# A change to a kernel

A Trainium2 kernel in raw Bass. Each change is traced through the code before it is run; then its result is given, and at the end why.

## The inputs

From the reference program:

~~~python
D_MODEL = 1024
BATCH = 1
SEQ = 256
DEPTH = 2
DEC_BATCH = 8
DEC_SEQ = 4
PAST_LEN = 2048
PAGE_SIZE = 128
MIX_WIDTH = D_MODEL
CONV_WIDTH = MIX_WIDTH // 2
CONV_K = 3
DN_HEADS = 4
DN_HEAD_DIM = (MIX_WIDTH - CONV_WIDTH) // DN_HEADS
DN_WIDTH = DN_HEADS * DN_HEAD_DIM
DN_CONV_K = 4
DN_CHUNK = 64
D_FF = 2816
N_EXPERTS = 8
TOP_K = 2
D_EXPERT = D_FF // 2
N_DENSE = (DEPTH + 1) // 2
N_MOE = DEPTH // 2
DEEPNORM_ALPHA = (2.0 * DEPTH) ** 0.25
DEEPNORM_BETA = (8.0 * DEPTH) ** -0.25
LN_EPS = 1e-5
RMS_EPS = 1e-6
OFF_CB = 0
OFF_CC = OFF_CB + CONV_WIDTH
OFF_CH = OFF_CC + CONV_WIDTH
OFF_QKV = OFF_CH + CONV_WIDTH
OFF_Z = OFF_QKV + 3 * DN_WIDTH
OFF_BETA = OFF_Z + DN_WIDTH
OFF_A = OFF_BETA + DN_HEADS
P_TOTAL = OFF_A + DN_HEADS
kernel_name = 'hymba_conv_gdn_deepnorm_adaln_step'
F32 = jnp.float32
_drawn_inputs = setup_inputs
def setup_inputs(seed: int = 0) -> dict:
    key = jax.random.key(seed)
    ks = jax.random.split(key, 32)
    nrm = jax.random.normal
    d = D_MODEL
    dt = jnp.exp(jax.random.uniform(ks[10], (DEPTH, DN_HEADS), F32, np.log(1e-3), np.log(1e-1)))
    return {
        'x_prompt': nrm(ks[0], (BATCH, SEQ, d), F32),
        'x_sample': nrm(ks[1], (DEC_BATCH, DEC_SEQ, d), F32),
        'state_conv': nrm(ks[2], (DEPTH, DEC_BATCH, CONV_K - 1, CONV_WIDTH), F32),
        'state_dn_conv': nrm(ks[3], (DEPTH, DEC_BATCH, DN_CONV_K - 1, 3 * DN_WIDTH), F32),
        'state_dn': 0.1 * nrm(ks[4], (DEPTH, DEC_BATCH, DN_HEADS, DN_HEAD_DIM, DN_HEAD_DIM), F32),
        'c_prompt': nrm(ks[5], (BATCH, d), F32),
        'c_sample': nrm(ks[6], (DEC_BATCH, d), F32),
        'w_in': nrm(ks[7], (DEPTH, d, P_TOTAL), F32) * d ** -0.5,
        'conv_w': nrm(ks[8], (DEPTH, CONV_K, CONV_WIDTH), F32) * CONV_K ** -0.5,
        'dn_conv_w': nrm(ks[9], (DEPTH, DN_CONV_K, 3 * DN_WIDTH), F32) * DN_CONV_K ** -0.5,
        'a_log': jnp.log(jax.random.uniform(ks[11], (DEPTH, DN_HEADS), F32, 1.0, 16.0)),
        'dt_bias': dt + jnp.log(-jnp.expm1(-dt)),
        'dn_norm_w': 1.0 + 0.02 * nrm(ks[12], (DEPTH, DN_HEAD_DIM), F32),
        'w_out': nrm(ks[13], (DEPTH, MIX_WIDTH, d), F32) * MIX_WIDTH ** -0.5 * DEEPNORM_BETA,
        'w_ada': nrm(ks[14], (DEPTH, d, 6 * d), F32) * d ** -0.5 * 0.2,
        'b_ada': 0.02 * nrm(ks[15], (DEPTH, 6 * d), F32),
        'ln_g': 1.0 + 0.02 * nrm(ks[16], (DEPTH, 2, d), F32),
        'ln_b': 0.02 * nrm(ks[17], (DEPTH, 2, d), F32),
        'w_ff_gate': nrm(ks[18], (N_DENSE, d, D_FF), F32) * d ** -0.5,
        'w_ff_up': nrm(ks[19], (N_DENSE, d, D_FF), F32) * d ** -0.5,
        'w_ff_down': nrm(ks[20], (N_DENSE, D_FF, d), F32) * D_FF ** -0.5 * DEEPNORM_BETA,
        'w_router': nrm(ks[21], (N_MOE, d, N_EXPERTS), F32) * d ** -0.5,
        'b_router': 0.01 * nrm(ks[22], (N_MOE, N_EXPERTS), F32),
        'w_exp_gate': nrm(ks[23], (N_MOE, N_EXPERTS, d, D_EXPERT), F32) * d ** -0.5,
        'w_exp_up': nrm(ks[24], (N_MOE, N_EXPERTS, d, D_EXPERT), F32) * d ** -0.5,
        'w_exp_down': nrm(ks[25], (N_MOE, N_EXPERTS, D_EXPERT, d), F32) * D_EXPERT ** -0.5 * DEEPNORM_BETA,
    }
def setup_inputs(seed=0):
    import zlib
    import numpy as np
    out = dict(_drawn_inputs(seed))
    spreads = {}
    factors = {'dn_norm_w': 7.359, 'b_router': 4.078}
    for name, (base, spread) in spreads.items():
        noise = np.random.default_rng([zlib.crc32(name.encode()), seed]).standard_normal(out[name].shape)
        drawn = base * np.exp(spread * noise) if base else spread * noise
        out[name] = jnp.asarray(drawn.astype(out[name].dtype))
    for name, factor in factors.items():
        out[name] = (out[name] * factor).astype(out[name].dtype)
    return out
~~~

## The kernel

This version passes the check below. Parts that the changes do not touch are left out, as marked.

~~~python
from contextlib import ExitStack
import concourse.bass as bass
from concourse import mybir
F32 = mybir.dt.float32
F32R = mybir.dt.float32r
ALU = mybir.AluOpType
ACT = mybir.ActivationFunctionType
AX_X = mybir.AxisListType.X
P = 128
D = 1024
KT = D // P
NP_ = 256
NSEQ = 8
NT = 4
NS = NSEQ * NT
N = NP_ + NS
DEPTH = 2
CW = 512
CT = CW // P
H = 4
QT = 3 * H
CK, DK = 3, 4
CE = NP_ + CK - 1 + NSEQ * (NT + CK - 1)
DE = NP_ + DK - 1 + NSEQ * (NT + DK - 1)
DS0 = NP_ + DK - 1
CS0 = NP_ + CK - 1
PTOT = 3592
FF = 2816
FT = FF // P
NE = 8
DX = FF // 2
XT = DX // P
QTR = KT // 2
ALPHA = (2.0 * DEPTH) ** 0.25
LN_EPS = 1e-5
RMS_EPS = 1e-6
NU = 9
DEC = 8
C1U = [1, 3, 5, 7, 8]
BLK = 2048
RAW = 6
SPLIT = 2
W_IN = [('k', 8), ('k', 9), ('q', 6), ('q', 7), ('v', 10), ('v', 11),
        ('z', 12), ('z', 13), ('c', 2), ('h', 4), ('c', 3), ('h', 5), ('b', 0), ('b', 1)]
ADA_CB = 6 * D // 512
LEVELS = [2, 4, 8, 16, 32, 64]
W_HI = [0, 1, 2, 4, 5, 6, 7, 3]
W_LOW = [0, 1, 4, 5, 6, 7, 2, 3]
GRP = {'A': (2, 3, [0, 1, 2, 3]), 'B': (6, 7, [4, 5, 6, 7])}
UNIT = 32
MOVING = 2 * N // UNIT - 1
NSLOT = (NE + MOVING) * UNIT
TT = 96
NTT = N // TT
SETS = 7
PER = P // UNIT
assert NE + MOVING == PER * (SETS - 1) + 1
WIDTH = [512, 512, 384]
RING = 3
XS = [(kind, c, k) for c in range(len(WIDTH)) for kind in ('gate', 'up') for k in range(KT)]
XS += [('down', h, k) for h in range(2) for k in range(XT)]
NX = len(XS)
# ... lines 63 to 72 stand in the diff
    return [j for j in range(MOVING) if j not in act_copies(s) + pool_copies(s)]
def width(s):
    return WIDTH[XS[s][1]] if XS[s][0] != 'down' else 512
def set_of(j):
    return NE // PER + j // PER
def order(s):
    return [0, 1, 6, 2, 3, 4, 5] if s == NX - 1 else list(range(SETS))
def set_done(s, t):
# ... lines 81 to 95 stand in the diff
EARLY = 3
ACT_UG = [0, 1, 2, 3, 4, 6, 8, 10, 12, 14]
DVE_UG = [5, 7, 9, 11, 13, 15]
WIDE = (512, 512, P)
ROUTER_PE = ("logits_made", "logits_turned", "placed")
ROUTER_DVE = ("logits_shifted", "sel_made")
FIRST3 = (7, 0)
def paired(l, c):
    return (l, c // 4) == (0, 0)
def ada_ends(l, c):
    return c % 2 == 1 if paired(l, c) else c % 4 == 3
def steps_of():
    s = [('start',), ('params',)]
    ada = [(l, c) for l in range(DEPTH) for c in range(ADA_CB)]
    last = []
    def more_ada(n=1):
        for _ in range(n):
            if ada:
                a = ada.pop(0)
                if last:
                    s.append(('adaT', *last.pop()))
                s.append(('ada', *a))
                if ada_ends(*a):
                    last.append(a)
    def flush():
        if last:
            s.append(('adaT', *last.pop()))
    def tile(l, m, t):
        s.append(('pt', l, m, t))
    for l in range(DEPTH):
        if l == 0:
            more_ada(2)
            flush()
            s.append(('u', 0, -1))
            more_ada()
            s.append(('st_in', 0))
            more_ada()
            flush()
        fill = [(m, t) for m in range(6, 14) for t in range(2)]
        def filler(n=1):
            for _ in range(n):
                ahead = fill[1:2] if fill[0] < (8, 0) else fill[1:3] if fill[0] == (8, 0) else fill[2:3]
                s.extend(('ts', l, *x) for x in ahead if fill[0] >= FIRST3)
                tile(l, *fill.pop(0))
        def cv(g, h):
            s.append(('cv', l, g, h))
        def solve(k, lev):
            s.append((k, l, lev, 'A'))
            s.append((k, l, lev, 'B'))
            if lev == 2:
                s.append((k, l, lev, 'C'))
        def step(k, lev, half):
            s.append((k, l, lev, half))
        def one(*names):
# ... lines 150 to 346 left out
        elif s[0] in ('pt', 'wo') and s[3] == 0:
# ... lines 348 to 368 left out
NORM_DVE = ("sum", "sum_squares", "uab", "mean", "centre0", "centre1", "var", "centre2",
# ... lines 370 to 397 left out
LOADS = []
# ... lines 399 to 410 left out
def slot_freed(slot):
    kind, v = LOADS[max(x for x in range(len(LOADS)) if x % RAW == slot)]
    if kind == 'lo':
        return lo_of(v)
    return ("bank_full1", v) if kind == 'tile' else ("ada_used", v + 1)
# ... lines 416 to 427 left out
def program(nc, ins, outs, steps=None):
    steps = STEPS if steps is None else steps
    with ExitStack() as ctx:
# ... lines 431 to 433 left out
        def S(name):
            if name not in sems:
                sems[name] = ctx.enter_context(nc.semaphore(name))
            return sems[name]
# ... lines 438 to 595 left out
        SGX = nc.alloc_sbuf_tensor_at("SGX", [P, SETS - 1, 512], F32, offset=uh_at)
# ... lines 597 to 602 left out
        OH = at_m("OH", 2 * NTT * D, [TT, NTT, NSLOT + P - UNIT], F32R)
        HX = at_m("HX", 0, [P, XT * NSLOT])
        o = max(XT * NSLOT, 2 * NTT * D + NTT * (NSLOT + P - UNIT))
        CPU = at_m("CPU", o, [P, 512]); o += 512
        UG = at_m("UG", o, [P, KT, NSLOT])
        YH = at_m("YH", o, [P, SETS, 512], F32R)
        YL = at_m("YL", o + SETS * 512, [P, SETS, 512], F32R); o += 2 * SETS * 512
        assert KT * NSLOT <= 2 * SETS * 512
        ST = at_m("ST", o, [P, SETS, N], F32R); o += SETS * N
        GLB = at_m("GLB", o, [P, 2, D]); o += 2 * D
        ZT = at_m("ZT", o, [P, 512]); o += 512 + 224
        XAL = at_m("XAL", o, [P, 2, KT])
        BS = at_m("BS", o, [P, 3, 2, 6]); o += 40
        MV = at_m("MV", o, [P, 3, 2]); o += 8
        RS = at_m("RS", o, [P, 3]); o += 8
        GSL = at_m("GSL", o, [P, SETS]); o += 8
        OWN = at_m("OWN", o, [P, SETS]); o += 8
        MASK4 = at_m("MASK4", o, [P, PER]); o += 8
        M2 = at_m("M2", o, [TT, NTT, 3]); o += 16
        G3 = at_m("G3", o, [P, SETS, 3]); o += 24
        GQ = at_m("GQ", o, [P, SETS, 6 * NTT]); o += 6 * NTT * SETS + 2
        o = max(o, (221280 - mask_at) // 4)
        GLQ = at_m("GLQ", o, [P, 2, 2 * P])
        IOTA = at_m("IOTA", o, [TT, NSLOT]); o += NSLOT
        IDX = at_m("IDX", o, [P, NE]); o += NE
        PR = at_m("PR", o, [TT, NTT, NE]); o += NTT * NE
        EQ = at_m("EQ", o, [TT, NTT, NE]); o += NTT * NE
        SELP = at_m("SELP", o, [TT, 2 * NTT + 1, NE]); o += (2 * NTT + 1) * NE
        SEL = SELP[:, NTT:2 * NTT, :]
        SE = at_m("SE", o, [TT, 2, NTT, NE]); o += 2 * NTT * NE
        SLOT = at_m("SLOT", o, [TT, NTT, NE]); o += NTT * NE
        OVER = at_m("OVER", o, [TT, NTT, NE]); o += NTT * NE
        SAME = at_m("SAME", o, [P, UNIT])
        PICK = at_m("PICK", o, [TT, 2, NTT, NE]); o += 2 * NTT * NE
        S12 = at_m("S12", o, [TT, 2 * NTT]); o += 8
        G12 = at_m("G12", o, [TT, 2 * NTT]); o += 8
        RED = at_m("RED", o, [TT, 8]); o += 8
        FOURTH = at_m("FOURTH", o, [P, PER, UNIT])
        BEFORE = at_m("BEFORE", o, [TT, NE, NE]); o += NE * NE
        TMP8 = at_m("TMP8", o, [TT, NE, NE]); o += NE * NE
        UNITS = at_m("UNITS", o, [TT, NE]); o += NE
        AHEAD = at_m("AHEAD", o, [TT, NE]); o += NE
        ENDS = at_m("ENDS", o, [TT, NE]); o += NE
        SHIFT = at_m("SHIFT", o, [TT, NE]); o += NE
        FIRST = at_m("FIRST", o, [TT, NE]); o += NE
        BEYOND = at_m("BEYOND", o, [TT, NE]); o += NE
        TMPX = at_m("TMPX", o, [TT, MOVING, NE]); o += MOVING * NE
        XIDF = at_m("XIDF", o, [TT, MOVING]); o += MOVING + 7
        IDM = at_m("IDM", o, [TT, NTT, TT + 6], F32R); o += NTT * (TT + 6) + 6
        GSEQ = at_m("GSEQ", o, [P, KT, NS]); o += KT * NS
        XID = at_m("XID", o, [TT, MOVING], mybir.dt.int32); o += MOVING + 7
        block = ctx.enter_context(nc.Block())
        def weights(s, j):
            if j < NE:
                return XW[:, s % RING, j, 0:width(s)]
# ... lines 658 to 665 stand in the diff
        def x_loaded(engine, s, half):
            engine.wait_ge(S(f"x_full{(2 * s + half) % RAW}"), 16 * (s // RING + 1))
        def ug_read(engine, v):
            if v in ACT_UG:
                engine.wait_ge(S("ug_read_act"), ACT_UG.index(v) + 1)
            else:
                engine.wait_ge(S("ug_read_dve"), DVE_UG.index(v) + 1)
        def walk(fn):
            fills = [0] * 8
            for i, s in enumerate(steps):
                fn(s, i, list(fills))
                for b, n in banks_of(s).items():
                    fills[b] += n
        def w_src(s):
            l, m = s[1], s[2]
            if s[0] == 'pt':
                c = W_IN[m][1] * 256
                return ins['w_in'][l, :, c:c + 256].rearrange("(k p) n -> p k n", p=P)
            return ins['w_out'][l, :, m * 256:m * 256 + 256].rearrange("(k p) n -> p k n", p=P)
        @block.sync
        def _(sp):
            owner = []
            def freed_by(kind):
                k, v = kind
                if k == 'lo':
                    return lo_of(v)
                return ("bank_full1", v) if k == 'tile' else ("ada_used", v + 1)
            def load(dst_cols, src, kind):
                n = len(owner)
                if n >= RAW:
                    name, v = freed_by(owner[n - RAW])
                    sp.wait_ge(S(name), v)
                sp.dma_start(dst_cols, src).then_inc(S(f"raw_full{n % RAW}"), 16)
                owner.append(kind)
            def step(s, i, base):
                n, m, a = POS[i]
                k = s[0]
                l = s[1] if len(s) > 1 else 0
                if k == 'start':
                    for c in range(3):
                        rows = min(P, N - c * P)
                        src = ins['x_prompt'][0, c * P:(c + 1) * P, :] if c < 2 else \
                            ins['x_sample'].rearrange("s t d -> (s t) d")
                        sp.dma_start(XIN[0:rows, c, :], src).then_inc(S("x_loaded"), 16)
                    sp.dma_start(CIN[0:1, :], ins['c_prompt']).then_inc(S("c_loaded"), 16)
                    sp.dma_start(CIN[1:9, :], ins['c_sample']).then_inc(S("c_loaded"), 16)
                    sp.wait_ge(S("pin_cleared"), 1)
                    for dst, src in (
                            (PIN[0:96, 0, :], ins['b_ada'].rearrange("l (j p) -> (l j) p", p=P)),
                            (PIN[0:32, 1, :], ins['ln_g'].rearrange("l i (j p) -> (l i j) p", p=P)),
                            (PIN[32:64, 1, :], ins['ln_b'].rearrange("l i (j p) -> (l i j) p", p=P)),
                            (PIN[64:66, 1, :], ins['dn_norm_w']),
                            (PIN[96:120, 1, :], ins['conv_w'].rearrange("l k (j p) -> (l k j) p", p=P)),
                            (PIN[0:96, 2, :], ins['dn_conv_w'].rearrange("l k (j p) -> (l k j) p", p=P))):
                        sp.dma_start(dst, src).then_inc(S("p_loaded"), 16)
                    sp.dma_start(ROW[0:1, 0:8], ins['dt_bias'].rearrange("(o l) h -> o (l h)", o=1)).then_inc(S("p_loaded"), 16)
                    sp.dma_start(ROW[0:1, 8:16], ins['a_log'].rearrange("(o l) h -> o (l h)", o=1)).then_inc(S("p_loaded"), 16)
                    with nc.allow_non_contiguous_dma("eight columns of w_in"):
# ... lines 724 to 775 left out
                elif k == 'moe':
                    w_of = {'gate': ins['w_exp_gate'], 'up': ins['w_exp_up'], 'down': ins['w_exp_down']}
                    for s_, (kind, c, k_) in enumerate(XS):
                        for half in range(2):
# ... lines 780 to 788 left out
                            src = w_of[kind][0, PER * half:PER * half + PER, k_ * P:k_ * P + P, 512 * c:512 * c + width(s_)]
                            sp.dma_start(XW[:, s_ % RING, PER * half:PER * half + PER, 0:width(s_)],
# ... lines 791 to 794 left out
                        if s_ in (RING + 1, RING + 2):
                            src = ins[('ln_g', 'ln_b')[s_ - RING - 1]][l, 1:2, :].rearrange("o (h q j) -> q o h j", h=2, q=PER)
                            for q in range(PER):
                                sp.dma_start(GLQ[UNIT * q:UNIT * q + UNIT, s_ - RING - 1, :].rearrange("p (h j) -> p h j", h=2),
                                             src[q].broadcast_to([UNIT, 2, P])).then_inc(S("p_loaded"), 16)
                    sp.wait_ge(S("y_done"), 3)
                    dst = outs[1].rearrange("s t (h q j) -> q (s t) h j", h=2, q=PER)
                    for q in range(PER):
                        sp.dma_start(dst[q], ZO[UNIT * q:UNIT * q + UNIT, 2, 0:2 * P].rearrange("p (h j) -> p h j", h=2)).then_inc(
                            S("y2_stored"), 16)
                    sp.wait_ge(S("y2_stored"), 16 * PER)
            walk(step)
        @block.gpsimd
        def _(pool):
# ... lines 809 to 880 left out
            unit = {j: pool.value_load(XID[0:1, j:j + 1], min_val=0, max_val=NE - 1) for j in POOL_MORE}
# ... lines 882 to 891 left out
        def _(pe):
# ... lines 893 to 952 left out
            def step(s, i, base):
# ... lines 954 to 1155 left out
                elif k == 'X':
# ... lines 1157 to 1167 left out
                    else:
# ... lines 1169 to 1171 left out
                        for x, u in enumerate(us):
                            for to, up, down in corners(s[2]):
                                mm = pe.matmul(bank[GRP[s[3]][to]][down, x * s[2]:x * s[2] + s[2]], MT[up, u, down], Tm[up, u, up],
                                               start=True, stop=True)
                                if x == len(us) - 1:
                                    mm.then_inc(full[GRP[s[3]][to]], 1)
                elif k == 'Y' and s[2] >= 32:
                    us = GRP[s[3]][2]
                    for to in ((0, 1) if s[2] == 32 else (0,)):
                        pe.wait_ge(read[GRP[s[3]][to]], base[GRP[s[3]][to]])
                    for to in ((0, 1) if s[2] == 32 else (1,)):
                        fill(base, GRP[s[3]][to])
                    for x, u in enumerate(us):
                        v = slice(x * s[2], x * s[2] + s[2])
                        for to, up, down in corners(s[2]):
                            b = GRP[s[3]][to if s[2] == 32 else 1]
# ... lines 1188 to 1277 left out
                elif k == 'lnm':
# ... lines 1279 to 1283 left out
                    pe.wait_ge(S("norm_dve"), norm_count(NORM_DVE, which, "sum"))
# ... lines 1285 to 1350 left out
                elif k == 'moe':
# ... lines 1352 to 1425 left out
                        if c == 0:
                            for v in range(EARLY):
                                piece(v, 0, 1)
                    for c in range(1, NTT):
                        pe.wait_ge(S("utl_made"), c + 1)
                        for v in range(EARLY):
                            mm = piece(v, c, 1)
                            if c == NTT - 1:
                                mm.then_inc(S("ug_full"), 1)
                    for v in range(EARLY, NUG):
                        if v == EARLY + 1:
                            pe.wait_ge(S("uth_made"), 6)
                            pe.wait_ge(S("utl_made"), 6)
                        if v == KT:
                            pe.wait_ge(S("onehot_made"), NTT + 1)
                        if v >= KT:
                            ug_read(pe, v - KT)
                        for x in range(2):
                            for c in range(NTT):
                                mm = piece(v, c, x)
                        mm.then_inc(S("ug_full"), 1)
                    def set_waits(s_, t):
                        kind, c, k_ = XS[s_]
                        if t < NE // PER:
                            x_loaded(pe, s_, t)
                        else:
                            pe.wait_ge(S("act_copied"), copied(act_copies, s_, t))
                            pe.wait_ge(S("dve_copied"), copied(dve_copies, s_, t))
                            pe.wait_ge(S("pool_copied"), copied(pool_copies, s_, t))
                        if s_ == 0:
                            ug_read(pe, KT + UG_BANK.index(t))
                        if k_ == 0 and kind == 'up':
                            pe.wait_ge(S("gate_read"), SETS * c + t + 1)
                        elif s_ > 0 and k_ == 0 and kind == 'gate':
                            pe.wait_ge(S("up_read"), SETS * (c - 1) + t + 1)
                        elif k_ == 0 and c == 0 and kind == 'down':
                            pe.wait_ge(S("up_read"), SETS * 2 + t + 1)
                            pe.wait_ge(S("h_turned"), turned(1, SETS - 1))
                        elif k_ == 0 and kind == 'down':
                            pe.wait_ge(S("yl_made"), t + 1)
                        if s_ == DOWN0 + KT and t == 0:
                            pe.wait_ge(S("h_turned"), turned(2, SETS - 1))
                    def unit_set(s_, t):
                        kind, c, k_ = XS[s_]
                        set_waits(s_, t)
                        units = range(PER * t, PER * t + PER if t < SETS - 1 else PER * t + 1)
                        if kind == 'down':
                            for q in range(PER):
                                if t < SETS - 1:
                                    u = PER * t + q
                                    to, w_ = bank[t][UNIT * q:UNIT * q + UNIT, :], weights(s_, u)
                                else:
                                    u = PER * t
                                    to, w_ = bank[t][UNIT * q:UNIT * q + UNIT, 0:P], weights(s_, u)[:, q * P:q * P + P]
# ... lines 1480 to 1486 stand in the diff
                                first = groups * x % PER
                                at_ = groups * x // PER * n_
                                for q in range(groups):
                                    g_ = first + q
# ... lines 1491 to 1497 stand in the diff
                            pe.wait_ge(S("share_made"), 1)
                        else:
                            pe.wait_ge(S("share_read"), t)
                        for c in range(NTT):
                            mm = pe.matmul(bank[7][:, c * (TT + 6):c * (TT + 6) + TT + 6], OH[:, c, t * P:t * P + P], IDM[:, c, :],
                                           start=True, stop=True)
                        return mm
                    def turn_x(c, h):
                        for j in range(4):
                            if c < 2:
                                mm = pe.transpose(bank[7][:, j * P:j * P + P], xT[:, 4 * h + j, c * P:c * P + P], ident[:, :])
                            else:
                                mm = pe.matmul(bank[7][NS * j:NS * j + NS, 0:P], xT[:, 4 * h + j, NP_:N], ident[:, :], start=True, stop=True)
                        return mm
                    def scatter(b, c, t, ts):
                        for y, of in enumerate((YH, YL)):
                            for q in range(1 if c < 2 else PER):
                                to, st, w_ = (bank[b][:, :], ST[:, t, c * P:c * P + P], of[:, t, :]) if c < 2 else \
                                    (bank[b][NS * q:NS * q + NS, 0:P], ST[:, t, NP_:N].bitcast(F32),
                                     of[:, t, q * P:q * P + P].bitcast(F32))
                                mm = pe.matmul(to, st, w_, start=(t == ts[0] and y == 0), stop=(t == ts[-1] and y == 1))
                        return mm
                    def out(c):
                        pe.wait_ge(S("yl_made"), SETS)
                        for t in range(SETS):
                            mm = scatter(7, c, t, range(SETS))
                        return mm
                    for s_ in range(NX):
                        for t in order(s_):
                            unit_set(s_, t)
                            if (s_, t) in AT7:
                                what, *of = AT7[s_, t]
                                pe.wait_ge(read[7], base[7] + IN7.index(AT7[s_, t]))
                                if AT7[s_, t] == ('mask', 0):
                                    ug_read(pe, KT + UG_BANK.index(7))
                                if AT7[s_, t] == ('rest', 0, 0):
                                    pe.wait_ge(S("share_read"), SETS)
                                if what == 'mask':
                                    mm = mask(*of)
                                elif what == 'rest':
                                    mm = turn_x(*of)
                                else:
                                    mm = out(*of)
                                mm.then_inc(full[7], 1)
                    pe.wait_ge(read[7], base[7] + len(IN7))
                    for c in range(3):
                        for x, t in enumerate(order(NX - 1)):
                            if c == 0:
                                pe.wait_ge(S("yl_made"), SETS + x + 1)
                            mm = scatter((7, 0, 1)[c], c, t, order(NX - 1))
                        mm.then_inc(S("y_full"), 1)
                    pe.wait_ge(S("y_parts"), 1)
                    pe.matmul(bank[2][:, 0:2], FOURTH[:, :, :].rearrange("p q i -> p (q i)"), MV[:, 2, :], start=True,
                              stop=True).then_inc(S("y_summed"), 1)
            walk(step)
        @block.scalar
        def _(act):
# ... lines 1555 to 1582 left out
            def step(s, i, base):
# ... lines 1584 to 1852 left out
                elif k == 'moe':
# ... lines 1854 to 1865 left out
                    for x, (to, src) in enumerate(((GT[:, 0, :], bank[7][:, :]), (GT[:, 1, :], bank[6][:, :]),
                                                   (GTQ[:, :, :], bank[7][:, 0:2 * P].rearrange("p (h j) -> p h j", h=2)))):
                        act.wait_ge(S("rows_full"), x + 1)
                        act.copy(to, src).then_inc(S("rows_read"), 1)
# ... lines 1870 to 1890 left out
                    for s_ in range(NX):
                        kind, c, k_ = XS[s_]
                        w_ = width(s_)
                        for t in order(s_):
                            if k_ == LASTK[kind] and kind == 'gate':
                                act.wait_ge(S("x_set"), set_done(s_, t))
                                if c > 0:
                                    act.wait_ge(S("h_turned"), turned(c - 1, t))
                                dst, src = (SGX[:, t, 0:w_], bank[t][:, 0:w_]) if t < SETS - 1 else \
                                    (SGU[:, 0:w_ // PER], bank[t][:, 0:w_ // PER])
                                act.activation(dst, src, ACT.Silu).then_inc(S("gate_read"), 1)
                            elif k_ == LASTK[kind] and kind == 'down':
# ... lines 1903 to 1923 left out
                            if (s_, t) not in AT7:
                                continue
                            what, *of = AT7[s_, t]
                            if what == 'mask':
                                read7(AT7[s_, t])
                                act.copy(ST[:, of[0], :].rearrange("p (c w) -> p c w", c=NTT),
                                         bank[7][:, 0:NTT * (TT + 6)].rearrange("p (c w) -> p c w", c=NTT)[:, :, 0:TT]).then_inc(read[7], 1)
                            elif what == 'rest':
                                read7(AT7[s_, t])
                                act.wait_ge(S("h_turned"), turned(len(WIDTH) - 1, SETS - 1))
                                x, h = of
# ... lines 1935 to 1949 left out
        def _(dve):
# ... lines 1951 to 2012 left out
            def step(s, i, base):
# ... lines 2014 to 2065 left out
                elif k == 'ba2':
# ... lines 2067 to 2070 left out
                    for kind in range(2):
                        dve.tensor_copy(w(16 * kind, 8).rearrange("p (h c) -> p c h", c=2), tk[:, 0:2, kind, :])
# ... lines 2073 to 2284 left out
                elif k == 'X':
                    b, _, us = GRP[s[3]]
                    n_ = len(us)
                    if s[2] >= 32:
                        for to, up, down in corners(s[2]):
                            b = GRP[s[3]][to]
# ... lines 2291 to 2293 left out
                        for to, _, _ in corners(s[2]):
                            dve.wait_ge(read[GRP[s[3]][to]], base[GRP[s[3]][to]] + 1)
                        return
                elif k == 'Y':
                    b, bt, us = GRP[s[3]]
                    n_ = len(us)
                    if s[2] >= 32:
                        for to, up, down in corners(s[2]):
                            b = GRP[s[3]][to if s[2] == 32 else 1]
# ... lines 2303 to 2309 left out
                        for to, _, _ in corners(s[2]):
                            b = GRP[s[3]][to if s[2] == 32 else 1]
# ... lines 2312 to 2477 left out
                elif k == 'moe':
# ... lines 2479 to 2484 left out
                    then(dve.tensor_scalar(BEFORE[:, :, :], BEFORE[:, :, :], float(UNIT), None, ALU.mult))
                    dve.tensor_scalar(FIRST[:, :], low_, float(UNIT), float(-UNIT), ALU.mult, ALU.add)
                    dve.tensor_scalar(BEYOND[:, :], low_, float(-UNIT), float(NE * UNIT), ALU.mult, ALU.add)
# ... lines 2488 to 2494 left out
                    for q in range(PER):
                        op = dve.tensor_scalar(OWN[UNIT * q:UNIT * q + UNIT, SETS - 1:SETS], OWN[UNIT * q:UNIT * q + UNIT, 0:1],
                                               -1.0, NSLOT - UNIT + P - UNIT * q + 1.0, ALU.mult, ALU.add)
                    then(op)
                    dve.tensor_scalar(OWN[:, 0:1], OWN[:, 0:1], -1.0, P + 1.0, ALU.mult, ALU.add)
                    then(dve.tensor_reduce(MASK4[:, :], ident[:, :].rearrange("p (q j) -> p q j", q=PER), AX_X, ALU.add))
# ... lines 2501 to 2527 left out
                    then(dve.tensor_tensor(TMP8[:, :, :], rep(bank[6][0:TT, 7 * NE:8 * NE], 2, NE),
                                           rep(IOTA[:, UNIT - 1:NE * UNIT:UNIT], 1, NE), ALU.is_gt))
# ... lines 2530 to 2534 left out
                    then(dve.scalar_tensor_tensor(OVER[:, :, :], place, UNIT + 0.5, rep(SHIFT[:, :], 1, NTT), ALU.is_gt, ALU.mult))
                    dve.nop().then_inc(S("place_read"), 1)
                    then(dve.tensor_tensor(SLOT[:, :, :], SLOT[:, :, :], OVER[:, :, :], ALU.add))
                    def picked(to, src):
                        then(dve.tensor_tensor(PICK[:, :, :, :], rep(src, 1, 2), SE[:, :, :, :], ALU.mult))
                        then(dve.tensor_reduce(to.rearrange("p (x c) -> p x c", x=2), PICK[:, :, :, :], AX_X, ALU.add))
# ... lines 2541 to 2570 left out
                    dve.tensor_copy(OH[:, :, NSLOT:].rearrange("p c (q w) -> p c q w", w=UNIT),
                                    rep(OH[:, :, NSLOT - UNIT:NSLOT].bitcast(F32), 2, PER - 1))
                    then(dve.scalar_tensor_tensor(ENDS[:, :], UNITS[:, :], float(UNIT), AHEAD[:, :], ALU.mult, ALU.add))
                    then(dve.tensor_tensor(TMPX[:, :, :], rep(ENDS[:, :], 1, MOVING),
                                           rep(IOTA[:, UNIT - 1:MOVING * UNIT:UNIT], 2, NE), ALU.is_lt))
# ... lines 2576 to 2596 left out
                    dve.wait_ge(S("nst_stored"), 64 * DEPTH)
                    x_loaded(dve, 0, 0)
                    x_loaded(dve, 0, 1)
                    js = dve_copies(0)
                    for v in DVE_UG:
                        dve.wait_ge(S("ug_full"), v + 1)
                        c0, c1 = UG_CUT[v // KT], UG_CUT[v // KT + 1]
                        dve.tensor_copy(UG[:, v % KT, c0:c1], bank[UG_BANK[v % KT]][:, 0:c1 - c0]).then_inc(S("ug_read_dve"), 1)
                        if v == 7:
                            gates()
                        for _ in range(2 if v in (11, 15) else 1):
                            j = js.pop(0)
                            unit[j] = dve.value_load(XID[0:1, j:j + 1], min_val=0, max_val=NE - 1)
                            copy(0, j)
                    def mixed(b, c, h, signal, n_):
                        w_ = WIDE[c]
                        v = slice(w_ * h, w_ * h + w_)
                        gt = GT[:, h, :] if c < 2 else GTQ[:, h, :]
                        dve.tensor_tensor(ZT[:, 0:w_], bank[b][:, 0:w_], gt, ALU.mult).then_inc(signal, 1)
                        dve.wait_ge(signal, n_)
                        then(dve.tensor_tensor(ZO[:, c, v], ZT[:, 0:w_], ZO[:, c, v], ALU.add))
                        return dve.bn_stats(BS[:, c, h, :], ZO[:, c, v])
                    for s_ in range(NX):
                        kind, c, k_ = XS[s_]
                        w_ = width(s_)
                        if s_ == RING + 1:
                            then(dve.tensor_reduce(SAME[:, :], ident[:, :].rearrange("p (q i) -> p i q", q=PER), AX_X, ALU.add))
                            then(dve.tensor_scalar(FOURTH[:, :, :], rep(SAME[:, :], 1, PER), 1.0 / PER, None, ALU.mult))
                        for t in order(s_):
                            if k_ == LASTK[kind] and kind == 'up':
                                dve.wait_ge(S("x_set"), set_done(s_, t))
                                dve.wait_ge(S("gate_read"), SETS * c + t + 1)
                                v, src = (SGX[:, t, 0:w_], bank[t][:, 0:w_]) if t < SETS - 1 else \
                                    (SGU[:, 0:w_ // PER], bank[t][:, 0:w_ // PER])
                                dve.tensor_tensor(v, v, src, ALU.mult).then_inc(S("up_read"), 1)
                            elif k_ == LASTK[kind] and kind == 'down':
                                if t < SETS - 1:
                                    dve.wait_ge(S("yh_made"), SETS * c + order(s_).index(t) + 1)
                                    dve.scalar_tensor_tensor(YL[:, t, :], bank[t][:, :], GSL[:, t:t + 1], YH[:, t, :].bitcast(F32),
                                                             ALU.mult, ALU.subtract).then_inc(S("yl_made"), 1)
                                else:
                                    dve.wait_ge(S("x_set"), set_done(s_, t))
                                    dve.scalar_tensor_tensor(ZT[:, :].rearrange("p (q j) -> p q j", q=PER), rep(bank[t][:, 0:P], 1, PER),
                                                             GSL[:, t:t + 1], rep(MASK4[:, :], 2, P),
                                                             ALU.mult, ALU.mult).then_inc(S("spread"), 1)
                                    dve.wait_ge(S("yh_made"), SETS * c + order(s_).index(t) + 1)
                                    dve.tensor_tensor(YL[:, t, :], ZT[:, :], YH[:, t, :].bitcast(F32),
                                                      ALU.subtract).then_inc(S("yl_made"), 1)
                            js = [j for j in dve_copies(s_ + 1) if set_of(j) == t]
                            if js and s_ + 1 < NX:
                                dve.wait_ge(S("x_set"), set_done(s_, t))
                                x_loaded(dve, s_ + 1, 0)
                                x_loaded(dve, s_ + 1, 1)
                                for j in js:
                                    copy(s_ + 1, j)
# ... lines 2652 to 2658 stand in the diff
                                        for b in range(2):
                                            dve.transpose(to[64 * b:64 * b + 64, h, :, :, :],
                                                          src[64 * h:64 * h + 64, b, :, :, :]).then_inc(S("h_turned"), 1)
                                else:
                                    dve.transpose(h_of(x, PER * y), SGU[:, 0:WIDTH[x] // PER]).then_inc(S("h_turned"), 1)
                            if (s_, t) not in AT7:
                                continue
                            what, *of = AT7[s_, t]
                            if what == 'mask':
                                dve.wait_ge(read[7], base[7] + IN7.index(AT7[s_, t]) + 1)
                                dve.tensor_copy(GQ[:, t, :].rearrange("p (c x) -> p c x", c=NTT),
                                                bank[7][:, 0:NTT * (TT + 6)].rearrange("p (c w) -> p c w", c=NTT)[:, :, TT:]).then_inc(
                                                    S("share_read"), 1)
                                if t == SETS - 1:
                                    dve.wait_ge(S("share_read"), SETS)
                                    then(dve.tensor_reduce(G3[:, :, :], GQ[:, :, :].rearrange("p t (c x) -> p t x c", x=3), AX_X, ALU.add))
                                    then(dve.tensor_tensor(OWN[:, :], OWN[:, :], G3[:, :, 0], ALU.is_equal))
                                    then(dve.tensor_tensor(OWN[:, :], OWN[:, :], G3[:, :, 1], ALU.mult))
                                    dve.tensor_tensor(GSL[:, :], G3[:, :, 2], OWN[:, :], ALU.add).then_inc(S("gsl_made"), 1)
                            elif what == 'out':
                                dve.wait_ge(full[7], base[7] + IN7.index(AT7[s_, t]) + 1)
                                then(mixed(7, of[0], 0, read[7], base[7] + IN7.index(AT7[s_, t]) + 1))
                    def side(c, x):
                        return GLB[:, x, :] if c < 2 else GLQ[:, x, :]
                    def centred(c):
                        v = ZO[:, c, 0:2 * WIDE[c]]
                        then(dve.scalar_tensor_tensor(v, v, MV[:, c, 0:1], side(c, 0), ALU.subtract, ALU.mult))
                    def closed(c):
                        v = ZO[:, c, 0:2 * WIDE[c]]
                        dve.wait_ge(S("ln_rstd"), 2 * DEPTH - 1 + 2 * c + 2)
                        dve.scalar_tensor_tensor(v, v, RS[:, c:c + 1], side(c, 1), ALU.mult, ALU.add).then_inc(S("y_done"), 1)
                    dve.wait_ge(S("p_loaded"), 160 + 32 + 32 * PER)
                    for c in range(3):
                        dve.wait_ge(S("y_full"), c + 1)
                        then(mixed((7, 0, 1)[c], c, 1, S("y_read"), c + 1))
                        if c < 2:
                            dve.bn_aggr(MV[:, c, :], BS[:, c, :, :]).then_inc(S("y_made"), 1)
                        else:
                            then(dve.bn_aggr(MV[:, c, :], BS[:, c, :, :]))
                            dve.scalar_tensor_tensor(MV[:, 2, 1:2], MV[:, 2, 0:1], MV[:, 2, 0:1], MV[:, 2, 1:2], ALU.mult,
                                                     ALU.add).then_inc(S("y_parts"), 1)
                        if c == 0:
                            dve.wait_ge(S("y_made"), 1)
                            centred(0)
                    dve.wait_ge(S("y_made"), 2)
                    centred(1)
                    dve.wait_ge(S("y_summed"), 1)
                    then(dve.tensor_copy(MV[:, 2, :], bank[2][:, 0:2]))
                    dve.scalar_tensor_tensor(MV[:, 2, 1:2], MV[:, 2, 0:1], MV[:, 2, 0:1], MV[:, 2, 1:2], ALU.mult,
                                             ALU.subtract).then_inc(S("y_made"), 1)
                    closed(0)
                    closed(1)
                    dve.wait_ge(S("y_made"), 3)
                    centred(2)
                    closed(2)
            walk(step)
_INS = ['x_prompt', 'x_sample', 'state_conv', 'state_dn_conv', 'state_dn', 'c_prompt', 'c_sample',
        'w_in', 'conv_w', 'dn_conv_w', 'a_log', 'dt_bias', 'dn_norm_w', 'w_out', 'w_ada', 'b_ada', 'ln_g', 'ln_b',
        'w_ff_gate', 'w_ff_up', 'w_ff_down', 'w_router', 'b_router', 'w_exp_gate', 'w_exp_up', 'w_exp_down']
_OUTS = [(1, NP_, D), (NSEQ, NT, D), (DEPTH, 1, CK - 1, CW), (DEPTH, 1, DK - 1, QT * P), (DEPTH, 1, H, P, P),
         (DEPTH, NSEQ, CK - 1, CW), (DEPTH, NSEQ, DK - 1, QT * P), (DEPTH, NSEQ, H, P, P)]
def kernel(**inputs):
    import numpy as _np
    import concourse.bacc as _bacc
    from concourse import mybir as _mybir
    from concourse.bass_utils import run_bass_kernel_spmd as _run
    nc = _bacc.Bacc("TRN2", target_bir_lowering=False, num_devices=1)
    arrays, ins, outs = {}, {}, []
    for name in _INS:
        a = _np.ascontiguousarray(inputs[name])
        arrays[f"in_{name}_dram"] = a
        ins[name] = nc.dram_tensor(f"in_{name}_dram", a.shape, _mybir.dt.from_np(a.dtype), kind="ExternalInput").ap()
    for i, shape in enumerate(_OUTS):
        outs.append(nc.dram_tensor(f"out_{i}_dram", shape, _mybir.dt.float32, kind="ExternalOutput").ap())
# ... lines 2733 to 2735 left out
~~~

## The check

Each version is built for the chip and then run in the instruction-level simulator with its race detector on. The run must end, and the outputs must be finite and agree with the reference within bounds. A version can fail by a data race, a semaphore race, a deadlock, NaN or inf, wrong values, a read of memory that it has not written, or a refusal by the build. The simulator fills memory that was never written with NaN and refuses most reads of bytes that still belong to an earlier tile.

## Change 1, to the kernel above

~~~diff
--- before.py
+++ after.py
@@ -63,10 +63,10 @@
 LASTK = {'gate': KT - 1, 'up': KT - 1, 'down': XT - 1}
 DOWN0 = XS.index(('down', 0, 0))
 DOWN1 = XS.index(('down', 1, 0))
-POOL_USUAL, POOL_MORE = [8, 14], [3, 6, 8, 12, 14, 16]
+POOL_USUAL, POOL_SOME, POOL_MORE = [8, 14], [6, 8, 12, 14, 16], [3, 6, 8, 12, 14, 16]
 MORE = (DOWN0, DOWN1, DOWN1 + 1)
 def pool_copies(s):
-    return POOL_MORE if s in MORE else POOL_USUAL
+    return POOL_MORE if s in MORE else POOL_SOME if DOWN0 < s < DOWN0 + 8 else POOL_USUAL
 def act_copies(s):
     return [j for j in range(1, 14, 2) if j not in pool_copies(s)]
 def dve_copies(s):
@@ -81,15 +81,23 @@
     return SETS * s + order(s).index(t) + 1
 def copied(of, s, t):
     return sum(len(of(x)) for x in range(s)) + sum(set_of(j) <= t for j in of(s))
-AT7 = {(2, t): ('mask', t) for t in range(SETS)}
+AT7 = {(3 + t, 4): ('mask', t) for t in range(SETS)}
 for _x in range(6):
-    AT7[DOWN0 + 6 + _x // 3, 2 * (_x % 3)] = ('rest', _x % 3, _x // 3)
+    AT7[(DOWN0 + 8, DOWN0 + 9, DOWN1 + 1, DOWN1 + 5, DOWN1 + 6, DOWN1 + 7)[_x], 4] = ('rest', _x % 3, _x // 3)
 for _c in range(3):
-    AT7[DOWN1 + 2 + _c, 0] = ('out', _c)
+    AT7[DOWN1 + 2 + _c, 4] = ('out', _c)
 IN7 = [('iota',)] + [AT7[_at] for _at in sorted(AT7)]
 TURN = {(2 * KT * (_c + 1) + 1 + _t, 3): (_c, _t) for _c in range(2) for _t in range(SETS - 1)}
 TURN |= {(2 * KT * (_c + 1) + SETS - 1, 5): (_c, SETS - 1) for _c in range(2)}
-TURN |= {(DOWN0 + 1 + _t // 2, 2 + 3 * (_t % 2)): (2, _t) for _t in range(SETS)}
+TURN |= {(DOWN0 + 1 + (_t + 1) // 2, (2, 5)[_t % 2]): (2, _t) for _t in range(4)}
+TURN |= {(DOWN0 + 4, 2): (2, 4), (DOWN0 + 5, 2): (2, 5), (DOWN0 + 6, 2): (2, 6)}
+def groups_of(c, t):
+    if t == SETS - 1:
+        return PER
+    return 1 if (c, t) in ((2, 4), (2, 5)) else 2
+TURNS = [(c, t) for c in range(len(WIDTH)) for t in range(SETS)]
+def turned(c, t):
+    return sum({1: 16, 2: 4, PER: 1}[groups_of(*x)] for x in TURNS[:SETS * c + t + 1])
 UG_CUT = (0, NSLOT // 2, NSLOT)
 NUG = 2 * KT
 UG_BANK = (0, 6, 7, 1, 2, 3, 4, 5)
@@ -658,8 +666,6 @@
             return CPU[:, 0:width(s)] if j == NE + MOVING - 1 else CP[:, j - NE, 0:width(s)]
         def split_columns(s, u, n):
             return weights(s, u).rearrange("p (j q i) -> p q j i", q=n, i=UNIT)
-        def turned(c, t):
-            return (PER * (SETS - 1) + 1) * c + min(PER * (t + 1), PER * (SETS - 1) + 1)
         def h_of(c, u, n=1):
             first = c * (PER * (SETS - 1) + 1) * WIDTH[0] // PER + u * WIDTH[c] // PER
             return HX[:, first:first + n * WIDTH[c] // PER]
@@ -1480,7 +1486,7 @@
                                 h_ = h_of(k_ // 4, u)[:, k_ % 4 * UNIT:k_ % 4 * UNIT + UNIT]
                                 mm = pe.matmul(to, h_, w_, start=(k_ == 0), stop=(k_ == LASTK[kind]))
                         else:
-                            groups = 2 if t < SETS - 1 else PER
+                            groups = groups_of(c, t)
                             n_ = width(s_) // groups
                             for x, u in enumerate(units):
                                 w_ = split_columns(s_, u, groups)
@@ -1491,7 +1497,7 @@
                                     mm = pe.matmul(bank[t][UNIT * g_:UNIT * g_ + UNIT, at_:at_ + n_],
                                                    UG[:, k_, UNIT * u:UNIT * u + UNIT], w_[:, q, :, :],
                                                    start=(k_ == 0 and at_ == 0),
-                                                   stop=(k_ == LASTK[kind] and u + PER // groups > units[-1]))
+                                                   stop=(k_ == LASTK[kind] and x + PER // groups >= len(units)))
                         mm.then_inc(S("x_set"), 1)
                     def mask(t):
                         if t == 0:
@@ -2652,7 +2658,14 @@
                             if (s_, t) in TURN:
                                 x, y = TURN[s_, t]
                                 dve.wait_ge(S("up_read"), SETS * x + y + 1)
-                                if y < SETS - 1:
+                                if groups_of(x, y) == 1:
+                                    to = h_of(x, PER * y, PER).rearrange("p (u j w) -> p u j w", u=PER, w=UNIT)
+                                    src = SGX[:, y, 0:WIDTH[x]].rearrange("p (j r w) -> p r j w", r=PER, w=UNIT)
+                                    for q in range(PER):
+                                        for r in range(PER):
+                                            dve.transpose(to[UNIT * r:UNIT * r + UNIT, q, :, :],
+                                                          src[UNIT * q:UNIT * q + UNIT, r, :, :]).then_inc(S("h_turned"), 1)
+                                elif y < SETS - 1:
                                     to = h_of(x, PER * y, PER).rearrange("p (z h j w) -> p h z j w", z=2, h=2, w=UNIT)
                                     src = SGX[:, y, 0:WIDTH[x]].rearrange("p (z j b w) -> p b z j w", z=2, b=2, w=UNIT)
                                     for h in range(2):
~~~

### Trace

1. The hunks in order.
 - Copies: `POOL_SOME` moves units 6, 12, 16 to the pool engine for s in 49..55 (semaphores `act_copied`, `dve_copied`, `pool_copied`; buffers CP, CPU).
 - `AT7`: the masks go from (2, t) to (3 + t, 4). The rests go to (56,4), (57,4), (60,4), (64,4), (65,4), (66,4). The outs go to (61..63, 4). This touches bank 7, `IN7`, `full[7]`, `read[7]`, `share_read`.
 - `TURN` for chunk 2 is respread; `groups_of` and a module-level `turned` arrive (HX, SGX, `h_turned`).
 - The inner `turned` goes.
 - `groups` in the matmul becomes `groups_of(c, t)`, and the `stop` test is reworded (banks 4 and 5 for chunk 2).
 - DVE gains a 16-transpose branch for the ungrouped sets.

2. Constants. MOVING = 17, NSLOT = 800, SETS = 7, PER = 4. XS has gate 0–7, up 8–15, then 16–31 and 32–47, DOWN0 = 48, DOWN1 = 59, NX = 70. `order(s)` is 0..6 except at s = 69.

3. Copies. Is each j copied exactly once? At s = 50 pool has 6, 8, 12, 14, 16, act has the odd 1..13, and DVE has the rest by `not in act_copies(s) + pool_copies(s)`. Pool registers come from `for j in POOL_MORE`, a superset. DVE registers are loaded from `dve_copies(0)`, where pool has only 8 and 14, so also a superset. `copied` sums per s with the same functions. The pool loop itself is left out. Nothing amiss in the printed lines.

4. Matmul layout, chunk 2, t = 4, groups = 1. n_ = 384. For x = 0: first 0, at_ 0, g_ = 0. For x = 3: first 3, at_ 0, g_ = 3. Each unit fills its own quadrant, columns 0:384, inside one bank. `start=(k_ == 0 and at_ == 0)` is true once per quadrant; the PSUM page of the Trainium skill says a first matmul clears its bank only on the quadrants it writes, so the four starts do not disturb each other. `stop` is x + 4 >= 4, true on the last k. For groups = 2 it is x >= 2, as before; for t = 6 it is 0 + 1 >= 1. Sound.

5. Transposes. `src[32q.., r, :, :]` is [32, 3, 32] at columns 128j + 32r + w. `to[32r.., q, :, :]` is [32, 3, 32] in the 384 words of units 4y..4y+3. Thus to[32r+i, q, j, w] = H[unit q, slot w, d = 128j + 32r + i], which is what the down matmul reads with `k_ % 4 * UNIT`. The operands are SBUF to SBUF with 32×32 blocks, which the DVE page allows, and there is one tensor input, so the two-quadrant hazard does not apply. Layout right.

6. `h_turned` counts. Chunks 0 and 1: 6·4 + 1 = 25 each, as in the removed function. Chunk 2: sets 0–3 give 16, sets 4 and 5 give 32, set 6 gives 1, total 49. DVE issues 4, 16 and 1 increments in the same branches. TURN keys: (49,2) set 0, (50,2) set 2, (50,5) set 1, (51,5) set 3, (52,2), (53,2), (54,2). Sets 1 and 2 swap, so would `turned(2, 1)` mislead? The printed waits on chunk 2 all use `turned(2, SETS - 1)` or `turned(len(WIDTH) - 1, SETS - 1)`, the full sum 99. PE waits it at s = 56, after the turn at s = 54. The swap is harmless.

7. HX over OH. OH lies at words 6144..8832 and HX chunk 1 reaches 6400. The masks read OH until s = 9; chunk-1 turns that reach past 6144 start after s = 33, behind `up_read`, hence behind `x_set` of later sets. PE matmuls complete in program order, so the masks are done.

8. `IN7` order. Sorted keys give the iota, masks 0..6 at s = 3..9, rest (0,0), (1,0), (2,0), out 0, 1, 2, rest (0,1), (1,1), (2,1). PE walks t ascending at those s, so indices match. out 0 at 61 needs rest (0,0) at 56, and PE waits `read[7]` for every earlier entry. `yl_made` reaches 7 at s = 58, before 61. Fine for PE.

9. Does every consumer of `AT7` take the mask number from the entry rather than from the loop? PE calls `mask(*of)`, so of[0] is used. Act writes `ST[:, of[0], :]`, also the entry. DVE, however, writes `dve.tensor_copy(GQ[:, t, :]...`, with t the loop variable of `for t in order(s_)`. The old key (2, t) made t equal to the mask number; the new key is (3 + t, 4).

10. DVE by hand. At s = 3, t = 4: GQ[:, 4, :] gets mask 0, `share_read` 1. At s = 6: GQ[:, 4, :] gets mask 3, `share_read` 4. At s = 9: GQ[:, 4, :] gets mask 6, `share_read` 7. Slices 0..3, 5, 6 are never written. Is t rebound before that line? The printed block between assigns x, y, `what`, `of`, js, b, h, q and r only, so t stays 4. No hunk alters the lines of the mask branch.

11. The guard after it is `if t == SETS - 1:`, that is 4 == 6, false on all seven trips. So the reduction to G3, the two updates of OWN, and `dve.tensor_tensor(GSL[:, :], ...).then_inc(S("gsl_made"), 1)` are never issued. GSL is never written and, in the printed lines, `gsl_made` stays 0.

12. Do the masks themselves stall? PE's mask(t) waits `share_read` >= t, and DVE still increments seven times, so PE passes, and `share_read` >= 7 at the first rest is met too. The overwrites of GQ[:, 4, :] are ordered through `share_read` and `read[7]`, so no race arises there.

13. Who meets the loss? At s = 58, DVE at t = 0 waits `yh_made` >= 1 before it reads `GSL[:, t:t + 1]`. `yh_made` comes from act in lines 1903–1923, which are left out. YL subtracts YH from bank × GSL, so YH must be act's rounding of the same scaled product, and act can use GSL safely behind a wait on `gsl_made`. That wait is not printed, but the semaphore's one printed increment is now gone. With it, act stops at s = 58, DVE stops at `yh_made`, and PE stops at s = 59 on `yl_made` >= 1.

14. Weighing. The layout, start flags, counts and bank 7 order close. The DVE mask branch with stale t fails on every schedule. If act waits for `gsl_made`, the run stops with act, DVE and PE blocked, before DVE's first GSL read. If it had no such wait, the first symptom would be a read of unwritten GSL. The semaphore's existence makes the hang far likelier. Forecast: a deadlock at the end of the first down half.

Verdict before the run: it deadlocks (chance of passing: 3 in 100).

### Result

The version deadlocked.

~~~text
DeadlockException: Deadlock detected!
simulate(): machine quiescent with 25 timeline(s) still parked — deadlock:
  Core 0: ACT is stuck at I-14384 (Activation, kernel.py:1912): gsl_made (Sem233) is 0 and must be >= 1. Nothing found on this core adds to it.
  Core 0: DVE is stuck at I-18240 (TensorScalarPtr, kernel.py:2641): yh_made (Sem234) is 0 and must be >= 1. ACT I-14384 (Activation, kernel.py:1912) would add 1, but ACT is stuck at it; 13 more instructions would add to it.
  Core 0: PE is stuck at I-11358 (Matmult, kernel.py:1487): yl_made (Sem201) is 0 and must be 
~~~

## Trying a fix

Steps 9 to 11 found it. The message agrees: ACT waits for `gsl_made` (0, needs 1) at line 1912, so DVE waits for `yh_made` (0, needs 1); PE waits for `yl_made`, its count cut off. DVE's slice and guard both need the entry's number, `of[0]`.

~~~diff
--- before.py
+++ after.py
@@ -2680,8 +2680,8 @@
                             if what == 'mask':
                                 dve.wait_ge(read[7], base[7] + IN7.index(AT7[s_, t]) + 1)
-                                dve.tensor_copy(GQ[:, t, :].rearrange("p (c x) -> p c x", c=NTT),
+                                dve.tensor_copy(GQ[:, of[0], :].rearrange("p (c x) -> p c x", c=NTT),
                                                 bank[7][:, 0:NTT * (TT + 6)].rearrange("p (c w) -> p c w", c=NTT)[:, :, TT:]).then_inc(
                                                     S("share_read"), 1)
-                                if t == SETS - 1:
+                                if of[0] == SETS - 1:
                                     dve.wait_ge(S("share_read"), SETS)
                                     then(dve.tensor_reduce(G3[:, :, :], GQ[:, :, :].rearrange("p t (c x) -> p t x c", x=3), AX_X, ALU.add))
~~~

At s = 3 to 9, `of[0]` runs 0 to 6, so all seven slices of GQ are written, and at s = 9 `share_read` is 7, the reduction runs and `gsl_made` becomes 1, long before s = 58. No `share_read` count or space changes. The remaining risk is a fault that the deadlock hid in the later rests, outs or down matmuls, or in left-out lines that depend on the old mask times; the printed orders and counts close, so a pass is likely. Chance of passing: 87 in 100.

The patched version passed the check.

The run confirms the cause: with both edits the version ends and its values are within bounds. The patched version was not run on a chip. The patch cures the fault: DVE files each mask in its own GQ slice and issues the `gsl_made` increment, and the new mask, rest and out times all stay. The two edits were not run apart, and no other printed place needs mending.

## Why change 1 failed

The rule, from code and message: a wait for a count that its semaphore has not yet reached needs an issued increment. Before the change the keys `(2, t)` made `t` the mask number, so the last trip met `if t == SETS - 1:`.

`if of[0] == SETS - 1:` alone would restore the increment, but `G3` would then take in six GQ slices that no printed line writes (not run). A chip would be harmed too: the program holds no increment for that wait, so it would hang there (not run).

The trace in hindsight. Steps 9 to 11 decided it, and they hold.

Two details are wrong. Step 10, "assigns x, y, `what`, `of`, js, b, h, q and r only": the lines also bind `v`, `src`, `to` and `j`, though never `t`. Step 12, "PE's mask(t) waits `share_read` >= t": mask 0 waits for `share_made` >= 1 instead; masks 1 to 6 do wait so.

Step 13 guessed ACT's wait on `gsl_made` from left-out lines; the message confirms it and settles the doubt in step 14. Step 3 left the pool loop unseen; the patched version passed with it.

To carry over. When a schedule table is rekeyed so that a loop variable no longer equals the entry's own number, check every engine's branch that consumes the table for uses of that variable, both as index and as last-trip test.
